# A change to a kernel

A Trainium2 kernel in raw Bass. Each change is traced through the code before it is run; then its result is given, and at the end why.

## The inputs

From the reference program:

~~~python
D_MODEL = 1024
BATCH = 1
SEQ = 512
DEPTH = 1
GRID_W = 64
CTX_LEN = 256
D_MIX = D_MODEL
GLA_WIDTH = D_MIX // 2
GLA_HEADS = 4
GLA_DV = GLA_WIDTH // GLA_HEADS
GLA_DK = GLA_DV // 2
GLA_QK = GLA_HEADS * GLA_DK
GLA_LOWRANK = 16
GLA_TAU = 16.0
GLA_CHUNK = 64
SC_WIDTH = D_MIX - GLA_WIDTH
D_FF = 2816
EPS = 1e-6
COL_K = 0
COL_V = COL_K + GLA_QK
COL_AF = COL_V + GLA_WIDTH
COL_AB = COL_AF + GLA_LOWRANK
COL_Q = COL_AB + GLA_LOWRANK
COL_OG = COL_Q + GLA_QK
COL_SB = COL_OG + GLA_WIDTH
COL_SC = COL_SB + SC_WIDTH
COL_SX = COL_SC + SC_WIDTH
D_IN = COL_SX + SC_WIDTH
POOL_WINDOWS = (2, 4, 8, 16)
N_POOL_GROUPS = len(POOL_WINDOWS)
POOL_WIDTH = D_MODEL
POOL_GROUP = POOL_WIDTH // N_POOL_GROUPS
HEAD_DIM = 64
N_Q_HEADS = D_MODEL // HEAD_DIM
N_KV_HEADS = 2
GQA_GROUP = N_Q_HEADS // N_KV_HEADS
WINDOW = 128
BLOCK = 128
ROPE_DIM = HEAD_DIM // 4
ROPE_THETA = 500000.0
Q_WIDTH = N_Q_HEADS * HEAD_DIM
KV_WIDTH = N_KV_HEADS * HEAD_DIM
CONV_WIDTH = 3
def setup_inputs(seed=0):
    out = dict(first_inputs(seed))
    for name, value in second_inputs(seed + 1).items():
        if name != "x":
            out[name + "_2"] = value
    return out
def setup_inputs(seed=0):
    import zlib
    import numpy as np
    out = dict(_drawn_inputs(seed))
    spreads = {}
    factors = {'b_af': 3.888,
     'b_ab': 5.084,
     'g_head': 3.786,
     'b_sc': 8.0,
     'b_cf': 8.0,
     'attn_norm_2': 2.886,
     'b_gate_2': 3.86,
     'q_norm_2': 8.0,
     'k_norm_2': 8.0,
     'sinks_2': 52.571,
     'conv_b_2': 5.133,
     'ffn_norm_2': 3.351}
    for name, (base, spread) in spreads.items():
        noise = np.random.default_rng([zlib.crc32(name.encode()), seed]).standard_normal(out[name].shape)
        drawn = base * np.exp(spread * noise) if base else spread * noise
        out[name] = jnp.asarray(drawn.astype(out[name].dtype))
    for name, factor in factors.items():
        out[name] = (out[name] * factor).astype(out[name].dtype)
    return out
~~~

## The kernel

This version passes the check below. Parts that the changes do not touch are left out, as marked.

~~~python
import concourse.bass as bass
from concourse import mybir
from contextlib import ExitStack
import numpy as np
F32 = mybir.dt.float32
F32R = mybir.dt.float32r
I32 = mybir.dt.int32
ALU = mybir.AluOpType
ACT = mybir.ActivationFunctionType
AX = mybir.AxisListType
P = 128
D = 1024
T = 512
TC = 256
KT = D // P
# ... lines 16 to 19 left out
ALL_CHUNKS = (T + TC) // P
# ... lines 21 to 53 left out
def shape_constants():
    c = np.zeros((P, CONST_COLS), np.float32)
    put = lambda name, a: c.__setitem__((slice(None), slice(CONST[name], CONST[name] + a.shape[-1])), a)
# ... lines 57 to 84 left out
def two_pi_parts():
    rest, parts = 2 * np.pi, []
    for _ in range(3):
# ... lines 88 to 93 left out
        self.engine, self.semaphore, self.count, self.loop = engine, semaphore, 0, None
# ... lines 95 to 104 left out
def build_program(nc, a, out):
# ... lines 106 to 131 left out
    mod = sb("mod", [P, 48, 2])
# ... lines 133 to 145 left out
    H = region(32, [("h_hi", [P, KT, T], F32R), ("h_lo", [P, KT, T], F32R)], [("result", [P, BLOCKS, D], F32)],
               [("mo2", [P, KT, T], F32)])
    h_hi, h_lo, result, mo2 = H["h_hi"], H["h_lo"], H["result"], H["mo2"]
# ... lines 149 to 155 left out
    with ExitStack() as mix1:
        scope.append(mix1)
        M |= region(16, [("hc_hi", [P, KT, TC], F32R), ("hc_lo", [P, KT, TC], F32R)],
# ... lines 159 to 164 left out
        M |= region(24, [("x_tok", [P, ALL_CHUNKS, D], F32)],
                    [("v_tok", [P, ALL_CHUNKS, 512], F32), ("B", [P, GH, T + TC], F32)],
                    [("mo", [P, KT, T], F32)])
        M |= region(8, [("ctxT", [P, KT, TC], F32)], [("k_ctx", [P, GH, TC], F32), ("s_tmp", [P, 512], F32)], [("oT", [P, GH, T], F32)])
        M |= region(6, [("par_rows", [P, PAR_TILES, P], F32), ("cond_rows", [P, P], F32)], [("al", [33, T + TC], F32), ("gw", [33, 512], F32)],
# ... lines 170 to 198 left out
    ps = ctx.enter_context(nc.psum_tensor("ps", [P, 8, 512], F32))
# ... lines 200 to 209 left out
    ROW_PARTS = [(2, 0, 512), (4, 0, 512), (5, 0, 256), (2, 256, 512), (4, 0, 256), (1, 256, 512)]
    ROW_BANKS = [3, 3, 5, 3, 4, 1]
# ... lines 212 to 218 left out
    def S(name):
        if name not in sems:
            sems[name] = ctx.enter_context(nc.semaphore(name))
        return sems[name]
    def columns(w, first):
        return lambda i: (w[0:D, bass.ds(first + P * i, P)].rearrange("(k p) m -> p k m", p=P), KT)
    def rows(w, first, n):
        return lambda i: (w[bass.ds(i * (n * P), n * P), first:first + 1024 // n].rearrange("(k p) m -> p k m", p=P), n)
    def quarters(w, first):
        return lambda i: (w[first:first + 4 * P, bass.ds(256 * i, 256)].rearrange("(k p) m -> p k m", p=P), 4)
# ... lines 229 to 254 left out
    FIRST, at = {}, 0
    for name, n, _, _ in PHASES:
        FIRST[name] = at
        at += n
    UNITS = at
# ... lines 260 to 263 left out
    PIECE_SLOTS, DOWN_SLOTS, DOWN_FIRST = 5, 2, 24
# ... lines 265 to 272 left out
    def load_ada(engine, n):
        chunk, k = n // 4, 2 * (n % 4)
        place, loaded, _ = ada_place(n)
        engine.dma_start(place, a["w_ada"][k * P:(k + 2) * P, 2048 + 512 * chunk:2560 + 512 * chunk]
                         .rearrange("(k p) m -> p k m", p=P)).then_inc(loaded, 16)
    def pieces_after(u):
        first = {3: 0, 4: 5, 5: 9, 6: 9, 7: 13, 8: 21, 9: DOWN_FIRST}
        return range(first[u], first[u + 1]) if u in first and u + 1 in first else ()
    def load_par_rows(engine, half):
        engine.wait_ge(S("rows_cleared"), 1)
        for name, first, n, src in PAR_LOADS[half::2]:
            r = PAR[name] + first
            engine.dma_start(par_rows[r % P:r % P + n, r // P, :], src).then_inc(S("par_loaded"), 16)
    def squares_of(k):
        return (norm_root, norm_rinv[:, 0:2 * TC].rearrange("p (i t) -> p i t", i=2)) if k == 1 else (norm_acc, norm_sq)
# ... lines 288 to 302 left out
    HEAD_PARTS = [slice(0, QH // 2), slice(QH // 2, QH), slice(QH, NQK)]
# ... lines 304 to 317 left out
    def h_done(i, m):
        if i < 2:
            return S("h_ready"), KT * i + m + 1
        if i >= 3:
            return S("h_ready"), 2 * KT + KT // 2 + KT * (i - 3) + m + 1
        return (S("h_ready_pool"), m // 2 + 1) if m % 2 else (S("h_ready"), 2 * KT + m // 2 + 1)
# ... lines 324 to 327 left out
    def _(sp):
# ... lines 329 to 340 left out
        for i, n in enumerate(PAIR_ORDER):
# ... lines 342 to 347 left out
            elif i == 5:
                sp.dma_start(x_tok[:, CHUNKS:, :], a["ctx"].rearrange("(t p) d -> p t d", p=P)).then_inc(S("ctx_loaded"), 16)
            elif i == 6:
                load_unit(1, 1, columns(w_in, COL_K)(0))
        for name, n, period, source in PHASES:
# ... lines 353 to 357 left out
            if u0 + n <= FIRST["out_s"]:
                for i in range(n):
                    if u0 + i >= 2:
                        load_unit(u0 + i, (u0 + i) % 4, cut(i // 4, i % 4))
                    if u0 + i == 3:
                        sp.wait_ge(S("ada_turned"), 5)
# ... lines 364 to 386 left out
        for n, (k0, k1, t0, t1) in enumerate(OUT_GROUPS):
            sp.wait_ge(S("result_copied"), n + 1)
            cols = slice(k0 * P, k1 * P)
# ... lines 390 to 393 left out
    def _(pool):
# ... lines 395 to 407 left out
        def stream(first, end):
            turns = (end - first) // 4
            with pool.Fori(0, turns) as turn:
                for u in range(first, first + 4):
                    split(turn * 4 + u, u % 4, turn * 16 + 16 * (u // 4 + 1))
            for u in range(first + 4 * turns, end):
# ... lines 414 to 418 left out
        def low_odd():
            for m in range(1, KT, 2):
                pool.wait_ge(S("shifted"), m // 2 + 1)
                pool.tensor_tensor(h_lo[:, m, :], normed(m), h_hi[:, m, :].bitcast(F32), ALU.subtract)\
# ... lines 423 to 430 left out
    def _(pe):
        def triple(dst, lhs_hi, lhs_lo, rhs_hi, rhs_lo, first, last):
            nc.tensor.matmul(dst, lhs_hi, rhs_hi, start=first, stop=False)
            nc.tensor.matmul(dst, lhs_hi, rhs_lo, start=False, stop=False)
            return nc.tensor.matmul(dst, lhs_lo, rhs_hi, start=False, stop=last)
        def wait_unit(u):
            pe.wait_ge(S("lo_split"), u + 1)
        def channels(dst, slot, hi, lo, tiles=range(KT), first=0, last=KT - 1):
            for k in tiles:
                mm = triple(dst, w_hi[:, slot, k * P:(k + 1) * P], w_lo[:, slot, k * P:(k + 1) * P],
                            hi[:, k, :], lo[:, k, :], k == first, k == last)
            return mm
        def tokens(dst, slot, hi, lo, k, k_unit, width, t, first, last):
            return triple(dst, hi[:, k, t * P:(t + 1) * P], lo[:, k, t * P:(t + 1) * P],
                          w_hi[:, slot, k_unit * width:(k_unit + 1) * width],
                          w_lo[:, slot, k_unit * width:(k_unit + 1) * width], first, last)
        def two_units(u, i, banks, before=lambda at: None):
            wait_unit(u)
            for at in range(KT + 4):
                before(at)
                for n in range(2):
                    k = at - 4 * n
                    if at >= 8 and n == 0 or k < 0 or k >= KT:
                        continue
                    if n == 0:
                        pe.wait_ge(*h_done(i, k))
                    elif k == 0:
                        wait_unit(u + 1)
                    mm = channels(ps[:, banks[n], :], (u + n) % 2, h_hi, h_lo, [k])
                    if k == KT - 1:
                        yield mm
        def ada_pair(i):
            n = PAIR_ORDER[i]
            pe.wait_ge(ada_first_loaded[i % FIRST_SLOTS], 16 * (i // FIRST_SLOTS + 1))
            for t in range(KT):
                j = t % 4
                mm = nc.tensor.matmul(ps[32 * j:32 * j + 32, PAIR_BANKS[n], (n % 2) * 256:(n % 2) * 256 + 256], cond_wide[:, t, :],
                                      ada_first[:, i % FIRST_SLOTS, t, :], start=(t < 4), stop=(t >= 4), skip_group_check=True)
            mm.then_inc(S("ada_first_used"), 1)
# ... lines 470 to 472 left out
            if chunk == 0:
                pe.wait_ge(S("proj_copied"), 8)
            for i in range(4):
                mm = nc.tensor.matmul(ps[:, bank, 4 * chunk + i:4 * chunk + i + 1], ada_acc[chunk][:, i * P:(i + 1) * P],
                                      const("ones"), start=True, stop=True)
            mm.then_inc(S("ada_out"), 1)
        def sum_squares(k, n):
            pe.wait_ge(S("norm_added"), added(k, ADDS[k]))
            whole = ADDS[k] == KT - 1
            acc = squares_of(k)[0]
            for t in range(n // P):
                mm = nc.tensor.matmul(ps[:, stat_bank(k), t:t + 1], acc[:, t * P:(t + 1) * P], const("mean"),
                                      start=(t == 0), stop=whole, skip_group_check=True)
            if not whole:
                pe.wait_ge(S("norm_squared"), KT * k + KT)
                for t in range(n // P):
                    mm = nc.tensor.matmul(ps[:, stat_bank(k), t:t + 1], norm_sq[:, (KT - 1) % 2, t * P:(t + 1) * P], const("mean"),
                                          start=False, stop=True, skip_group_check=True)
            mm.then_inc(S("norm_ss"), 1)
        def spread(k, n, done):
            pe.wait_ge(S("norm_inverted"), SUMMED.index(k) + 1)
            for t in range(n // P):
                mm = nc.tensor.matmul(ps[:, stat_bank(k), t * P:(t + 1) * P], token_rinv[:, k, t:t + 1].broadcast_to([P, P]),
                                      const("ident", P), start=True, stop=True)
            mm.then_inc(S(done), 1)
        def sum_tiles(k, bank_free):
            pe.wait_ge(*bank_free)
            for m in range(KT):
                pe.wait_ge(S("norm_squared"), KT * k + m + 1)
                nc.tensor.matmul(ps[:, 7, :], const("mean").broadcast_to([P, P]), norm_sq[:, m % 2, :], start=(m == 0), stop=(m == KT - 1))\
                    .then_inc(S("norm_ss" if m == KT - 1 else "square_used"), 1)
        def turn_inputs(ns):
            for n in ns:
                if n in (0, 4):
                    pe.wait_ge(S(f"x_loaded_{n // 4}"), 16)
                elif n == 8:
                    pe.wait_ge(S("par_loaded"), PAR_DMAS * 16)
                elif n == 10:
                    pe.wait_ge(S("ctx_loaded"), 16)
                if n >= 12:
                    pe.wait_ge(S("ctx_turned"), n - 11)
                elif n >= 4:
                    pe.wait_ge(S("turned_out"), {10: 7, 11: 10}.get(n, n - 3))
                for r in range(4):
                    if n < 8:
                        src = x_tok[:, r, n * P:(n + 1) * P]
                    elif n < 10:
                        if r == 3:
                            continue
                        src = par_rows[:, 3 * (n - 8) + r, :]
                    else:
                        k = 2 * (n - 10) + r // 2
                        src = x_tok[:, CHUNKS + r % 2, k * P:(k + 1) * P]
                    mm = nc.tensor.transpose(ps[:, TURN_BANKS[n], r * P:(r + 1) * P], src, const("ident", P))
                mm.then_inc(S("turned"), 1)
        def turn_row(i):
            pe.wait_ge(S("ada_rows"), i + 1)
            if i == 3:
                pe.wait_ge(S("mod_ready"), 1)
            tiles = range(8 + 4 * i, 12 + 4 * i) if i < 2 else range(2 * (i - 2), 2 * (i - 2) + 2)
            for r, m in enumerate(tiles):
                mm = nc.tensor.matmul(ps[:, ROW_BANKS[i], 2 * m:2 * m + 2], v_tok[:, i, r * P:(r + 1) * P], const("pick", 2), start=True, stop=True)
            if i >= 1:
                mm.then_inc(S("ada_turned"), 1)
        pe.wait_ge(S("consts_loaded"), 32)
        pe.wait_ge(S("cond_loaded"), 32)
        nc.tensor.transpose(ps[:, 5, 0:2 * KT], cond_rows[0:2 * KT, :], cst[0:2 * KT, CONST["ident"]:CONST["ident"] + 2 * KT])\
            .then_inc(S("cond_turned"), 1)
        turn_inputs(range(8))
        pe.wait_ge(S("cond_ready"), 2)
        ada_pair(0)
        ada_pair(1)
        turn_inputs(range(8, 10))
        sum_squares(0, T)
        turn_row(0)
        ada_pair(2)
        spread(0, T, "rinv_ready")
        ada_pair(3)
        turn_row(1)
        ada_pair(4)
# ... lines 553 to 572 stand in the diff
                pe.wait_ge(S("gw_loaded"), 64)
            if c >= 2:
                pe.wait_ge(S("gate_min"), c - 1)
            nc.tensor.matmul(ps[:, 4 + c % 2, :], al[:, c * P:(c + 1) * P], gw[:, :], start=True, stop=True)\
                .then_inc(S("gates_mm"), 1)
        def sums(n):
            c = STATE_ORDER[n]
            if n == 0:
                pe.wait_ge(S("gate_done"), 2)
                pe.wait_ge(S("proj_copied"), 7)
            else:
                pe.wait_ge(S("sums_copied"), n)
            for h in range(GH):
                for d, way in ((0, "upto"), (1, "from")):
                    mm = nc.tensor.matmul(ps[d * DK:(d + 1) * DK, 0, h * P:(h + 1) * P],
# ... lines 588 to 595 stand in the diff
                mm = channels(ps[:, bank, 0:TC], u, hc_hi, hc_lo, [k])
                if k == KT - 1:
                    mm.then_inc(S("units_done"), 1)
        gates(0)
        gates(1)
        wait_unit(2)
        channels(ps[:, 0, :], 0, h_hi, h_lo)
        gates(2)
        gates(3)
        channels(ps[:, 1, 0:TC], 0, hc_hi, hc_lo).then_inc(S("units_done"), 1)
        gates(4)
        gates(5)
        pe.wait_ge(S("mod_ready"), 1)
        pe.wait_ge(S("norm_scaled"), 2 * KT)
        for u in (3, 4):
            wait_unit(u)
            channels(ps[:, 3 + u, :], u % 2, h_hi, h_lo).then_inc(S("units_done"), 1)
            ada_sum(u - 3)
        pe.wait_ge(S("gate_min"), ALL_CHUNKS)
        for i in range(4):
            u = FIRST["v"] + i
            wait_unit(u)
            for kk in range(2):
                k = 2 * i + kk
                for t in range(ALL_CHUNKS):
                    if i == kk == 0 and t in (0, 4):
                        pe.wait_ge(S("proj_copied"), 4 if t == 0 else 12)
                    hi, lo, tt = (h_hi, h_lo, t) if t < CHUNKS else (hc_hi, hc_lo, t - CHUNKS)
                    mm = tokens(ps[:, 2 + t, :], u % 2, hi, lo, k, kk, 512, tt, k == 0, k == KT - 1)
                if kk == 1:
                    mm.then_inc(S("units_done"), 1)
                if 2 <= k < 8:
                    sums(k - 2)
                if k in (2, 4, 6, 7):
                    ada_sum({2: 2, 4: 3, 6: 4, 7: 5}[k])
        def branch(tile, part):
            n, half = part // 2, part % 2
            u = FIRST["branch"] + 4 * tile + n
            if half == 0:
                wait_unit(u)
                if tile >= 1:
                    pe.wait_ge(S("branch_act" if n == 2 else "branch_dve"), (3 * tile, 3 * tile, 2 * tile, 3 * tile - 2)[n] - (n == 0))
                elif n == 0:
                    pe.wait_ge(S("sums_copied"), ALL_CHUNKS)
                elif n == 1:
                    pe.wait_ge(S("mod_ready"), 2)
                elif n == 2:
                    pe.wait_ge(S("v_copied"), 2)
            mm = channels(ps[:, n, :], u % 2, h_hi, h_lo, range(4 * half, 4 * half + 4))
            if half:
                mm.then_inc(S("units_done"), 1)
        def turn_keys(n):
            pe.wait_ge(S("ke_ready"), n + 1)
            if n >= 2:
                pe.wait_ge(S("ket_copied"), n - 1)
            for h in range(GH):
                mm = nc.tensor.transpose(ps[:, 4 + 3 * (n % 2), h * P:(h + 1) * P], g_z[:, n % 2, h * P:(h + 1) * P],
                                         const("ident", P))
            mm.then_inc(S("ke_turned"), 1)
        def states(n, c):
            pe.wait_ge(S("ket_copied"), n + 1)
            if n >= 1:
                pe.wait_ge(S("state_read"), n)
            keys = (g_qe, g_att)[n % 2]
            for h in range(GH):
                mm = nc.tensor.matmul(ps[:, 5, h * P:(h + 1) * P], keys[:, h * P:(h + 1) * P],
                                      v_tok[:, c, h * P:(h + 1) * P], start=True, stop=True)
            mm.then_inc(S("state_mm"), 1)
        branch(0, 0)
        branch(0, 1)
        pe.wait_ge(S("v_copied"), ALL_CHUNKS)
        turn_keys(0)
        for n, c in enumerate(STATE_ORDER):
            if n + 1 < ALL_CHUNKS:
                turn_keys(n + 1)
            states(n, c)
            branch(0, n + 2)
        def level(c, n):
            step = LV * c + n
            z = g_z[:, step % 2, :].rearrange("p (h t) -> p h t", h=GH)
# ... lines 676 to 681 left out
            for h in range(GH):
                for bank, at, half_at in ((4, 0, 1), (5, DK, 0)):
                    zh = z[at:at + DK, h, :]
# ... lines 685 to 694 left out
        def outputs(c):
# ... lines 696 to 698 left out
            for h in range(GH):
                cols = slice(h * P, (h + 1) * P)
# ... lines 701 to 714 left out
        def out_tile(name, m, hi, lo, ready):
            u = FIRST[name] + m // 2
            first = name == "out_s"
            if m % 2 == 0:
                wait_unit(u)
            for k in range(4):
                if m == 0:
                    pe.wait_ge(S("y_ready"), ready + k + 1)
                at = k * 256 + (m % 2) * P
                mm = triple(ps[:, MIX_BANKS[m], :], w_hi[:, u % 2, at:at + P], w_lo[:, u % 2, at:at + P],
                            hi[:, k, :], lo[:, k, :], first and k == 0, not first and k == 3)
            if m % 2:
                mm.then_inc(S("units_done"), 1)
            elif not first:
                mm.then_inc(S("out_done"), 1)
        for c in range(CHUNKS):
            for n in range(LV):
# ... lines 732 to 734 left out
                elif n >= 2:
# ... lines 736 to 757 left out
        sum_squares(2, T)
        spread(2, T, "rinv_spread")
        sum_tiles(3, (S("rinv_ready"), 3))
        def ffn(i, up, down, modulation, between):
# ... lines 762 to 764 left out
            for mm in two_units(f, modulation, (0, 1)):
                mm.then_inc(S("units_done"), 1)
            for r in (2, 3):
                if i == 1:
                    if r == 2:
                        sum_squares(6, T)
                    else:
                        spread(6, T, "rinv_spread")
                wait_unit(f + r)
                channels(ps[:, r, :], (f + r) % 2, h_hi, h_lo).then_inc(S("units_done"), 1)
            with pe.Fori(1, FT // 2) as turn:
                for r in range(4):
# ... lines 777 to 781 left out
                    channels(ps[:, r, :], (f + r) % 2, h_hi, h_lo).then_inc(S("units_done"), 1)
# ... lines 783 to 800 left out
        sum_squares(4, T)
        ada_sum(6)
        ada_sum(7)
        spread(4, T, "rinv_ready")
        def token_units(name, n_k, width, bank, first_wait, after=lambda i: None):
            for i in range(KT // n_k):
                u = FIRST[name] + i
                wait_unit(u)
                for kk in range(n_k):
                    k = n_k * i + kk
                    if first_wait:
                        pe.wait_ge(*h_done(3, k))
                    for t in range(BLOCKS):
                        mm = tokens(ps[:, bank + t, 0:width], u % 2, h_hi, h_lo, k, kk, width, t, k == 0, k == KT - 1)
                mm.then_inc(S("units_done"), 1)
                after(i)
        def token_stats(i):
            if i == 0:
                pe.wait_ge(S("qkv_copied"), 1)
                sum_squares(5, T)
            elif i == 1:
                spread(5, T, "rinv_spread")
# ... lines 823 to 825 left out
        pe.wait_ge(S("rinv_ready"), 6)
        token_units("kv2", 4, 256, 0, False)
        def gate_part(s, part):
# ... lines 829 to 835 left out
            mm = channels(ps[:, s % 2, :], u % 2, h_hi, h_lo, (range(3), range(3, 6), range(6, 8))[part])
# ... lines 837 to 848 left out
        for p in range(8):
# ... lines 850 to 854 left out
            channels(ps[:, 4 + p % 4, :], u % 2, h_hi, h_lo).then_inc(S("units_done"), 1)
# ... lines 856 to 870 left out
        for i in range(2):
            u = FIRST["wpool"] + i
            wait_unit(u)
            for n in range(4):
# ... lines 875 to 878 left out
                for kk in range(2):
                    at = ((g % 2) * 2 + kk) * 256 + m * P
                    mm = triple(ps[:, 4 + n, :], w_hi[:, u % 2, at:at + P], w_lo[:, u % 2, at:at + P],
# ... lines 882 to 885 left out
        def scores(s):
# ... lines 887 to 891 left out
            first = (n - 1 if n else 0) * P
            for i in range(4):
                h = 4 * g + i
                rows = slice((h % 2) * HD, (h % 2) * HD + HD)
                dst = ps[:, 2 + i % 2, (i // 2) * 256 + (0 if n else P):(i // 2) * 256 + 256]
                mm = nc.tensor.matmul(dst, qT[rows, h // 2, n * P:(n + 1) * P], kT[rows, h // 8, first:(n + 1) * P],
                                      start=True, stop=True)
            mm.then_inc(S("scores_mm"), 1)
        def turn_probs(s):
# ... lines 901 to 906 left out
            for i in range(4):
                if i == 2 and s >= 2 and s % 2 == 0:
                    pe.wait_ge(S("share_copied"), s // 2)
                for half in halves(n):
                    at = (i % 2) * 256 + half * P
                    mm = nc.tensor.transpose(ps[:, 4 + i // 2, at:at + P],
# ... lines 913 to 915 left out
        def weigh(s):
# ... lines 917 to 920 left out
            at = (2 * g % 4) * P
            for half in halves(n):
                for odd in range(2):
                    mm = nc.tensor.matmul(ps[odd * HD:(odd + 1) * HD, 6 + g // 2, at:at + 2 * P],
# ... lines 925 to 957 left out
        for half in range(2):
            for m in range(2):
# ... lines 960 to 962 left out
                for k in range(4 * half, 4 * half + 4):
                    if m == 0:
                        pe.wait_ge(S("y2_ready"), k + 1)
                    mm = channels(ps[:, m, :], u % 2, y2_hi, y2_lo, [k])
                if half:
                    mm.then_inc(S("units_done"), 1)
        for m in range(2, KT):
            u = FIRST["out2"] + m
            wait_unit(u)
            channels(ps[:, m, :], u % 2, y2_hi, y2_lo).then_inc(S("units_done"), 1)
# ... lines 973 to 980 left out
        def results(m, i):
# ... lines 982 to 984 left out
            elif (m, i) == (7, 0):
# ... lines 986 to 990 left out
    def _(act):
# ... lines 992 to 996 left out
        def square(k, m, src, wait, n=T):
# ... lines 998 to 1000 left out
            if k in TILED:
                if m >= 2:
                    act.wait_ge(S("square_used"), 7 * TILED.index(k) + m - 1)
                elif k - 1 in SUMMED:
# ... lines 1005 to 1007 left out
            elif m == 0:
# ... lines 1009 to 1011 left out
            elif m >= 3:
# ... lines 1013 to 1035 left out
        def copy_row(i):
            act.wait_ge(S("ada_first_used"), 2 * i + 2 if i < 2 else i + 3)
            bank, first, end = ROW_PARTS[i]
            activate(v_tok[:, i, 0:end - first], ps[:, bank, first:end], ACT.Copy).then_inc(S("ada_rows"), 1)
# ... lines 1040 to 1044 left out
        def x_shifted(m):
            act.wait_ge(S("shift_ready"), m // 2 + 1)
            shifted(0, m, h_hi, lambda m: mod[:, m, 0:1])
        for m in range(4):
            x_shifted(m)
        for i in range(4):
            act.wait_ge(S("turned"), 11 + i)
            activate(ctxT[:, 2 * i:2 * i + 2, :].rearrange("p k t -> p (k t)"), ps[:, TURN_BANKS[10 + i], :], ACT.Copy).then_inc(S("ctx_turned"), 1)
        for m in range(KT):
            square(1, m, lambda m: ctxT[:, m, :], lambda m: act.wait_ge(S("ctx_turned"), m // 2 + 1), TC)
# ... lines 1055 to 1057 left out
        root(1, TC)
# ... lines 1059 to 1066 left out
        for m in range(KT):
            shifted(1, m, hc_hi, lambda m: mod[:, m, 1:2], TC)
        def copy_k(j):
            act.wait_ge(S("units_done"), FIRST["k"] + j + 1)
            bank = 2 - 2 * j
            for i in range(2):
                activate(p2[0:DK, 2 * j + i, :], ps[i * DK:(i + 1) * DK, bank, :], ACT.Copy).then_inc(S("proj_copied"), 1)
                activate(k_ctx[0:DK, 2 * j + i, :], ps[i * DK:(i + 1) * DK, bank + 1, 0:TC], ACT.Copy).then_inc(S("proj_copied"), 1)
# ... lines 1075 to 1079 left out
        activate(al[0:32, T:T + TC], ps[0:32, 1, 0:TC], ACT.Copy).then_inc(S("low_copied"), 1)
# ... lines 1081 to 1182 left out
        for c in range(CHUNKS):
            for n in range(LV):
# ... lines 1185 to 1190 left out
                elif n == 1:
# ... lines 1192 to 1194 left out
                elif n == 2:
# ... lines 1196 to 1210 left out
        def copy_rinv(k, dst):
            act.wait_ge(S("rinv_spread"), {2: 1, 5: 2, 6: 3}[k])
            activate(dst, ps[:, stat_bank(k), :], ACT.Copy).then_inc(S("rinv_ready"), 1)
# ... lines 1214 to 1216 left out
        def modulate(k, i, shift, residual):
# ... lines 1218 to 1220 left out
            for m in range(KT):
                shifted(i, m, h_hi, shift)
        modulate(3, 2, lambda m: mod[:, 24 + m, 0:1], 0)
# ... lines 1224 to 1259 left out
        for m in range(KT):
            act.wait_ge(*x_done(1, m))
            activate(h_hi[:, m, :], xT[:, m, :], ACT.Copy, scale=column("attn_norm_2", m)).then_inc(S("h_hi_ready"), 1)
        for m in range(KT):
            square(5, m, lambda m: xT[:, m, :], lambda m: act.wait_ge(*x_done(1, m)))
        def head_squares(i):
            cols = HEAD_PARTS[i]
            cols = slice(cols.start * HD, cols.stop * HD)
# ... lines 1268 to 1276 left out
        for n, (name, cols) in enumerate((("q2a", slice(0, 512)), ("q2b", slice(512, 1024)))):
# ... lines 1278 to 1306 left out
        for p in range(8):
# ... lines 1308 to 1317 left out
            elif p == 5:
# ... lines 1319 to 1331 left out
        def probs(s):
            n = s // 4
            act.wait_ge(S("max_negated"), s + 1)
            keys = slice(0 if n else P, 2 * P)
# ... lines 1336 to 1373 left out
        for m in range(KT):
            act.wait_ge(*x_done(2, m))
            activate(h_hi[:, m, :], xT[:, m, :], ACT.Copy, scale=column("ffn_norm_2", m)).then_inc(S("h_hi_ready"), 1)
# ... lines 1377 to 1379 left out
        ffn(1, "up2")
        for n, (k0, k1, t0, t1) in enumerate(OUT_GROUPS):
            act.wait_ge(S("result_turned"), n + 1)
            used = (k1 - k0) * (t1 + 1 - t0) * P
            activate(result[:, t0:t1 + 1, k0 * P:k1 * P], ps[:, OUT_BANKS[n], 0:used].rearrange("p (t d) -> p t d", t=t1 + 1 - t0),
                     ACT.Copy).then_inc(S("result_copied"), 1)
    @block.vector
    def _(dve):
        order = Order(dve, S("vector_order"))
        vec = nc.vector
        vec.memset(cond_wide[:, :, :], 0.0).then_inc(S("cond_cleared"), 1)
        vec.memset(par_rows[:, :, :], 0.0).then_inc(S("rows_cleared"), 1)
        vec.memset(small[:, 80:81], 0.0).then_inc(S("f_hi_ready"), 2)
        vec.memset(small[:, 81:82], 0.0).then_inc(S("f_ready"), 2)
        def turned_out(n):
            dve.wait_ge(S("turned"), n + 1)
            bank = TURN_BANKS[n]
            if n < 8:
                dst, src = xT[:, n, :], ps[:, bank, :]
            else:
                dst, src = par[:, 3 * (n - 8) * P:3 * (n - 7) * P], ps[:, bank, 0:3 * P]
            vec.tensor_copy(dst, src).then_inc(S("turned_out"), 1)
        for n in range(8):
            turned_out(n)
        def add_squares(k, n=T):
            for m in range(1, ADDS[k] + 1):
                add_square(k, m, n)
        def add_square(k, m, n):
            dve.wait_ge(S("norm_squared"), KT * k + m + 1)
            if m >= 2:
                dve.wait_ge(S("norm_added"), added(k, m - 1))
            acc, buffers = squares_of(k)
            vec.tensor_tensor(acc[:, 0:n], acc[:, 0:n], buffers[:, m % 2, 0:n], ALU.add).then_inc(S("norm_added"), 1)
        def invert(k, n=T):
            dve.wait_ge(S("norm_rooted"), k + 1)
            if k in TILED:
                vec.reciprocal(norm_rinv[:, :], norm_root[:, :]).then_inc(S("rinv_ready"), 1)
                return
            vec.reciprocal(token_rinv[:, k, 0:n // P], token_root[:, k, 0:n // P]).then_inc(S("norm_inverted"), 1)
        def scaled(i, m, src, scale, n, rinv):
            if m >= 4:
                dve.wait_ge(*h_done(i, m - 4))
            elif i == 1:
                dve.wait_ge(*h_done(0, m + 4))
            vec.scalar_tensor_tensor(normed(m)[:, 0:n], src(m), scale(m), rinv, ALU.mult, ALU.mult)\
                .then_inc(S("norm_scaled"), 1)
        def low_part(i, m, hi, lo, shift, n=T):
            if i >= 2 and m % 2:
                return
            dve.wait_ge(S("h_hi_ready"), KT * i + m + 1)
            vec.scalar_tensor_tensor(lo[:, m, :], normed(m)[:, 0:n], shift(m), hi[:, m, :].bitcast(F32),
                                     ALU.add, ALU.subtract).then_inc(S("h_ready"), 1)
        def modulated(k, i, src, scale, shift, hi, lo, n=T):
            dve.wait_ge(S("rinv_ready"), k + 1)
            rinv = norm_rinv[:, :] if k in TILED else ps[:, stat_bank(k), 0:n]
            for m in range(KT):
                scaled(i, m, src, scale, n, rinv)
                if m >= 1:
                    low_part(i, m - 1, hi, lo, shift, n)
            low_part(i, KT - 1, hi, lo, shift, n)
        add_squares(0)
        for n in range(8, 10):
            turned_out(n)
        vec.memset(gw[:, :], 0.0).then_inc(S("gw_cleared"), 1)
        vec.memset(al[32:33, :], 1.0).then_inc(S("gw_cleared"), 1)
        invert(0)
        def add_bias(tiles, bank):
            return vec.tensor_tensor(mod[:, tiles, :], ps[:, bank, 2 * tiles.start:2 * tiles.stop].rearrange("p (m i) -> p m i", i=2),
                                     column("b_ada", tiles.start, tiles.stop - tiles.start).unsqueeze(2)
                                     .broadcast_to([P, tiles.stop - tiles.start, 2]), ALU.add)
        dve.wait_ge(S("ada_turned"), 1)
        order.done(add_bias(slice(8, 16), ROW_BANKS[0]))
        order.wait()
        for i in range(2):
            ins = vec.scalar_tensor_tensor(scale_in[:, i, :], mod[:, 8:16, i], 1.0, column("g_pre_mix", 0, KT), ALU.add, ALU.mult)
            if i == 0:
                order.done(ins)
        ins.then_inc(S("mod_ready"), 1)
        dve.wait_ge(S("mod_ready"), 1)
        dve.wait_ge(S("rinv_ready"), 1)
# ... lines 1460 to 1476 stand in the diff
            place, loaded, turns = ada_place(n)
            dve.wait_ge(loaded, 16 * turns)
            chunk = n // 4
            acc = ada_acc[chunk][:, :]
            if n % 4 == 0 and 2 <= chunk < 6:
                dve.wait_ge(S("ada_out"), chunk - 1)
            for kk in range(2):
                k = 2 * (n % 4) + kk
                w, s = place[:, kk, :], cond[:, k, 0:1]
                if k == 0:
                    ins = vec.tensor_scalar(acc, w, s, None, ALU.mult)
                else:
                    dve.wait_ge(S("ada_added"), 2 * n + kk)
                    ins = vec.scalar_tensor_tensor(acc, w, s, acc, ALU.mult, ALU.add)
                ins.then_inc(S("ada_added"), 1)
        def late_bias(chunks, bank):
            dve.wait_ge(S("ada_out"), chunks.stop)
            cols = slice(4 * chunks.start, 4 * chunks.stop)
            order.done(vec.tensor_tensor(mod[:, 16 + cols.start:16 + cols.stop, 0], ps[:, bank, cols],
                                         column("b_ada", 16 + cols.start, cols.stop - cols.start), ALU.add))
            order.wait()
        def late_modulation():
            late_bias(slice(0, 6), 1)
            order.done(vec.tensor_tensor(gate_out[:, 0, :], mod[:, 16:24, 0], column("g_post_mix", 0, KT), ALU.mult))
            vec.scalar_tensor_tensor(scale_in[:, 2, :], mod[:, 32:40, 0], 1.0, column("g_pre_ffn", 0, KT), ALU.add, ALU.mult)\
                .then_inc(S("mod_ready"), 1)
        def ffn_gate():
            late_bias(slice(6, 8), 0)
            order.done(vec.tensor_tensor(gate_out[:, 1, :], mod[:, 40:48, 0], column("g_post_ffn", 0, KT), ALU.mult))
            order.wait()
        for c in range(ALL_CHUNKS):
            dve.wait_ge(S("gate_abs"), c + 1)
            vec.tensor_scalar(gate_min[:, c, :], ps[:, 4 + c % 2, :], 0.0, None, ALU.min).then_inc(S("gate_min"), 1)
            ada_piece(c)
        dve.wait_ge(S("proj_copied"), 8)
        vec.tensor_copy(p1[DK:P, :, :], p2[0:DK, :, :]).then_inc(S("p_copied"), 1)
        vec.tensor_copy(k_ctx[DK:P, :, :], k_ctx[0:DK, :, :]).then_inc(S("p_copied"), 1)
        EARLY_KEYS = 18
        for n in range(6, 10):
            ada_piece(n)
        dve.wait_ge(S("gate_min"), ALL_CHUNKS)
        for i in range(2):
            dve.wait_ge(S("gate_log"), i + 1)
            cs = slice(3 * i, 3 * i + 3)
            vec.tensor_tensor(G[:, cs, :], gate_min[:, cs, :], G[:, cs, :], ALU.subtract).then_inc(S("gate_done"), 1)
        dve.wait_ge(S("proj_copied"), 12)
        vec.tensor_copy(p2[DK:P, :, :], p1[0:DK, :, :]).then_inc(S("p_copied"), 1)
        Bc = B[:, :, :].rearrange("p h (c t) -> p h c t", t=P)
        def ends(cs):
            order.done(vec.tensor_copy(dec[0:DK, :, cs], Bc[0:DK, :, cs, P - 1]))
            order.done(vec.tensor_copy(dec[DK:P, :, cs], Bc[DK:P, :, cs, 0]))
            order.wait()
        def ke_offset(n, c):
            if n >= 2:
                dve.wait_ge(S("ke_ready"), n - 1)
            vec.tensor_tensor(g_e[:, n % 2, :].rearrange("p (h t) -> p h t", h=GH), Bc[:, :, c, :],
                              dec[:, :, c:c + 1].broadcast_to([P, GH, P]), ALU.subtract).then_inc(S("ke_offset"), 1)
        def ke(n, c):
            dve.wait_ge(S("ke_decay"), n + 1)
            if n >= 2:
                dve.wait_ge(S("ke_turned"), n - 1)
            e, z = (b[:, n % 2, :].rearrange("p (h t) -> p h t", h=GH) for b in (g_e, g_z))
            if c >= CHUNKS:
                ins = vec.tensor_tensor(z, e, k_ctx[:, :, (c - CHUNKS) * P:(c - CHUNKS + 1) * P], ALU.mult)
            else:
                vec.tensor_tensor(z[0:DK], e[0:DK], p2[0:DK, :, c * P:(c + 1) * P], ALU.mult)
                ins = vec.tensor_tensor(z[DK:P], e[DK:P], p1[DK:P, :, c * P:(c + 1) * P], ALU.mult)
            ins.then_inc(S("ke_ready"), 1)
        def keep_state(n, c):
            dve.wait_ge(S("state_mm"), n + 1)
            fwd = {4: s_tmp[0:DK, :], 5: SS[0:DK, 0, :], 0: SS[0:DK, 1, :], 1: SS[0:DK, 2, :], 2: SS[0:DK, 3, :]}
            bwd = {5: s_tmp[DK:P, :], 4: SS[DK:P, 3, :], 3: SS[DK:P, 2, :], 2: SS[DK:P, 1, :], 1: SS[DK:P, 0, :]}
            todo = ([(fwd[c], ps[0:DK, 5, :])] if c in fwd else []) + ([(bwd[c], ps[DK:P, 5, :])] if c in bwd else [])
            for dst, src in todo:
                ins = vec.tensor_copy(dst, src)
            ins.then_inc(S("state_read"), 1)
        for n in range(10, EARLY_KEYS):
            ada_piece(n)
        dve.wait_ge(S("p_copied"), 3)
        dve.wait_ge(S("sums_copied"), 2)
        ends(slice(CHUNKS, ALL_CHUNKS))
# ... lines 1558 to 1565 left out
        ends(slice(0, CHUNKS))
# ... lines 1567 to 1596 left out
        def take(step):
# ... lines 1598 to 1601 left out
            elif c:
# ... lines 1603 to 1647 left out
        def head_gate(last):
            tok = slice(T - P, T) if last else slice(0, T - P)
# ... lines 1650 to 1658 left out
        def advance(rows, dst, src, c):
            for h in range(GH):
                cols = slice(h * P, (h + 1) * P)
# ... lines 1662 to 1664 left out
        up, down = slice(0, DK), slice(DK, P)
# ... lines 1666 to 1671 left out
        for c in range(CHUNKS):
            for n in range(LV):
# ... lines 1674 to 1681 left out
                elif n == 1:
                    branch_taps(c)
                elif n == 2:
# ... lines 1685 to 1687 left out
                elif n == 3:
# ... lines 1689 to 1704 left out
        def gated_residual(k, r, gate, mo_tile, hs):
            invert(k)
            dve.wait_ge(S("rinv_ready"), k + 1)
            dve.wait_ge(*h_done(hs, KT - 2))
            dve.wait_ge(*h_done(hs, KT - 1))
# ... lines 1710 to 1721 left out
        add_squares(2)
# ... lines 1723 to 1725 left out
        modulated(3, 2, lambda m: xT[:, m, :], lambda m: scale_in[:, 2, m:m + 1], lambda m: mod[:, 24 + m, 0:1], h_hi, h_lo)
        def ffn_pair(i, up, j, s, n):
# ... lines 1728 to 1733 left out
            if i == 0:
# ... lines 1735 to 1737 left out
                for dr, dc in taps:
                    cut = lambda d, n: (slice(max(0, 1 - d), n - max(0, d - 1)), slice(max(0, d - 1), n - max(0, 1 - d)))
# ... lines 1740 to 1747 left out
            else:
                for src, dst, first, sem in ((norm_t, acc, 0, "taps_done"), (norm_sq, f_act[:, s, :], FT, None)):
                    if first:
                        dve.wait_ge(S("centered_val"), n + 1 - FT)
                    for tap, d in ((1, 1), (0, 2)):
                        ins = vec.scalar_tensor_tensor(dst[:, d:], src[:, s, 0:T - d], column("conv_w_2_a", j + (tap * 2 * FT + first)),
# ... lines 1754 to 1794 left out
        turned = 2 * HALF_ROPE
# ... lines 1796 to 1799 left out
        add_squares(4)
        invert(4)
        ffn_gate()
        dve.wait_ge(S("rinv_ready"), 5)
        def plain_low(i, m, gain):
            dve.wait_ge(S("h_hi_ready"), KT * i + m + 1)
            vec.scalar_tensor_tensor(h_lo[:, m, :], xT[:, m, :], column(gain, m), h_hi[:, m, :].bitcast(F32),
# ... lines 1807 to 1816 left out
        add_squares(5)
# ... lines 1818 to 1857 left out
        for p in range(8):
# ... lines 1859 to 1862 left out
            elif p == 7:
# ... lines 1864 to 1895 left out
        def maxima(s):
            n, g = s // 4, s % 4
            keys = slice(0 if n else P, 2 * P)
# ... lines 1899 to 1902 left out
            for i in range(4):
                h = 4 * g + i
                at = (i // 2) * 256
                vec.tensor_tensor_reduce(scores_sb[:, (s % 2) * 4 + i, keys], ps[:, 2 + i % 2, at + keys.start:at + 256],
# ... lines 1907 to 1909 left out
            hs = slice(4 * g, 4 * g + 4)
            vec.tensor_scalar(stat[:, 1, hs], stat[:, 0, hs], -1.0, None, ALU.mult).then_inc(S("max_negated"), 1)
            if g % 2:
                dve.wait_ge(S("max_negated"), s + 1)
                hs = slice(4 * g - 4, 4 * g + 4)
                vec.tensor_tensor(stat[:, 3, hs], sinks[:, hs], stat[:, 1, hs], ALU.add).then_inc(S("sink_offset"), 1)
        def shares(half):
            n, i = half // 2, half % 2
            stat, hs = att_stat[:, n % 2], slice(8 * i, 8 * i + 8)
# ... lines 1919 to 1935 left out
        for s in range(STEPS):
# ... lines 1937 to 1947 left out
            elif s >= 2 and gate_done_in(s - 2) in (6, 7):
                pool_gated(gate_done_in(s - 2))
            for k in {9: (0, 1), 10: (2, 3), 11: (4,), 13: (5,), 14: (6,), 15: (7,)}.get(s, ()):
# ... lines 1951 to 1953 left out
                order.done(attention_gated(slice(k, k + 1), slice(0, 2 * P)))
            if s == STEPS - 2:
                order.wait()
                dve.wait_ge(S("o_scaled"), 2 * BLOCKS - 1)
                attention_gated(slice(0, 4), slice(2 * P, T)).then_inc(S("y2_sum"), 1)
        shares(2 * BLOCKS - 1)
        order.wait()
        order.done(attention_gated(slice(4, KT), slice(2 * P, 3 * P)))
# ... lines 1962 to 1969 left out
        attention_gated(slice(4, KT), slice(3 * P, T)).then_inc(S("y2_sum"), 1)
# ... lines 1971 to 1979 left out
        dve.wait_ge(S("rinv_ready"), 7)
# ... lines 1981 to 1985 left out
MATRICES = {"x": (T, D), "ctx": (TC, D), "w_ada": (D, 6 * D), "w_in": (D, -1), "w_af": (16, -1), "w_ab": (16, -1),
# ... lines 1987 to 2004 left out
~~~

## The check

Each version is built for the chip and then run in the instruction-level simulator with its race detector on. The run must end, and the outputs must be finite and agree with the reference within bounds. A version can fail by a data race, a semaphore race, a deadlock, NaN or inf, wrong values, a read of memory that it has not written, or a refusal by the build. The simulator fills memory that was never written with NaN and refuses most reads of bytes that still belong to an earlier tile.

## Change 1, to the kernel above

~~~diff
--- before.py
+++ after.py
@@ -553,20 +553,7 @@
         ada_pair(5)
         turn_row(2)
         turn_row(3)
-        turn_inputs(range(10, 14))
-        def between_products(at):
-            if at == 2:
-                ada_pair(6)
-            elif at == 3:
-                turn_row(4)
-            elif at == 4:
-                pe.wait_ge(S("ctx_turned"), 4)
-                ada_pair(7)
-                sum_squares(1, TC)
-            elif at == 5:
-                turn_row(5)
-            elif at == 7:
-                spread(1, TC, "rinv_ready")
+        turn_inputs(range(10, 12))
         def gates(c):
             if c == 0:
                 pe.wait_ge(S("low_copied"), 2)
@@ -588,8 +575,30 @@
                                           G[:, c, h * P + d * DK:h * P + (d + 1) * DK], const(way, P), start=True, stop=True)
             mm.then_inc(S("sums_mm"), 1)
         pe.wait_ge(S("turned_out"), 10)
-        for _ in two_units(0, 0, (0, 2), between_products):
-            pass
+        first = lambda n, k: channels(ps[:, 2 * n, :], n, h_hi, h_lo, [k])
+        wait_unit(0)
+        for k in range(4):
+            if k == 2:
+                turn_inputs(range(12, 14))
+            pe.wait_ge(*h_done(0, k))
+            first(0, k)
+        ada_pair(6)
+        ada_pair(7)
+        wait_unit(1)
+        first(1, 0)
+        first(1, 1)
+        sum_squares(1, TC)
+        turn_row(4)
+        first(1, 2)
+        first(1, 3)
+        for k in range(4, KT):
+            if k == 5:
+                turn_row(5)
+            elif k == KT - 1:
+                spread(1, TC, "rinv_ready")
+            pe.wait_ge(*h_done(0, k))
+            first(0, k)
+            first(1, k)
         for k in range(KT):
             pe.wait_ge(*h_done(1, k))
             for u, bank in ((0, 1), (1, 3)):
@@ -1460,17 +1469,23 @@
         x_scaled = lambda m: scaled(0, m, lambda m: xT[:, m, :], lambda m: scale_in[:, 0, m:m + 1], T, ps[:, stat_bank(0), :])
         for m in range(4):
             x_scaled(m)
-        for m in range(KT):
-            if m % 2 == 0:
-                dve.wait_ge(S("ada_turned"), m // 2 + 2)
-                add_bias(slice(m, m + 2), ROW_BANKS[2 + m // 2]).then_inc(S("shift_ready"), 1)
-            low_part(0, m, h_hi, h_lo, lambda m: mod[:, m, 0:1])
-            if m < 4:
-                x_scaled(m + 4)
-            if m == 3:
-                add_squares(1, TC)
-            elif m == 6:
+        def shift_pair(m):
+            dve.wait_ge(S("ada_turned"), m // 2 + 2)
+            add_bias(slice(m, m + 2), ROW_BANKS[2 + m // 2]).then_inc(S("shift_ready"), 1)
+        x_low = lambda m: low_part(0, m, h_hi, h_lo, lambda m: mod[:, m, 0:1])
+        shift_pair(0)
+        shift_pair(2)
+        for m in range(4):
+            x_low(m)
+        for m in range(4, KT):
+            x_scaled(m)
+        add_squares(1, TC)
+        for m in range(4, KT, 2):
+            shift_pair(m)
+            x_low(m)
+            if m == 6:
                 invert(1, TC)
+            x_low(m + 1)
         modulated(1, 1, lambda m: ctxT[:, m, :], lambda m: scale_in[:, 1, m:m + 1], lambda m: mod[:, m, 1:2], hc_hi, hc_lo, TC)
         gate_min = B[:, :, :].rearrange("p h t -> p (h t)").rearrange("p (c n) -> p c n", c=ALL_CHUNKS)
         def ada_piece(n):
~~~

### Trace

1. Hunks in order.
 - PE: `turn_inputs(range(10, 14))` becomes `range(10, 12)`, and `between_products` goes, with its `pe.wait_ge(S("ctx_turned"), 4)`. Touches TURN_BANKS[10..13], `turned`, `ctx_turned`.
 - PE: `two_units(0, 0, (0, 2), ...)` becomes a hand-written order over banks 0 and 2, w slots 0 and 1, with `turn_inputs(12..13)`, `ada_pair(6)`, `ada_pair(7)`, `sum_squares(1)`, `turn_row(4)`, `turn_row(5)` and `spread(1)` at new places.
 - DVE: the loop over m is split into `shift_pair`, `x_low`, `x_scaled`, `add_squares(1)` and `invert(1)`. Touches `ada_turned`, `shift_ready`, `h_ready`, `norm_scaled`, `norm_added`, `norm_inverted`.

2. Are the products still complete? `first(0, k)` covers k = 0..3 and then 4..7 on bank 0. `first(1, k)` covers 0, 1, 2, 3 and then 4..7 on bank 2, slot 1. `channels` sets start at k == 0 and stop at k == 7. `wait_unit(0)` and `wait_unit(1)` stand before first use. The old consumer was `for _ ...: pass`, so no `units_done` increment is lost. `first(1, 0..3)` follows the wait h_ready >= 4. Complete.

3. Do the DVE counts match? `shift_pair(m)` waits for `ada_turned` m//2 + 2: 2, 3, 4, 5 for m = 0, 2, 4, 6. `turn_row(1..5)` brings 1..5. The banks are ROW_BANKS[2..5] = 5, 3, 4, 1, as before. `shift_ready` reaches 2 after the first two pairs, which lets ACT run `x_shifted(0..3)`. `x_low(0..3)` takes h_ready to 4, and x_scaled(4) waits for h_ready >= 1, x_scaled(7) for 4. Each slot's ACT and DVE readers are done, because low_part itself waits on `h_hi_ready`. x_low(4..7) run in order, so h_ready counts 5..8. Closed.

4. Is there a cycle? PE at k = 2 waits for `ctx_turned` 1 and 2. ACT reaches the ctx copies after `x_shifted(0..3)`, which need `shift_ready` 2, that is `ada_turned` 3 from `turn_row(3)`, issued earlier. ACT's copies 0 and 1 need `turned` 11 and 12, from n = 10 and 11, also issued earlier. Copies 2 and 3 need 13 and 14, issued at k = 2 once h_ready reached 2.
 `sum_squares(1)` needs DVE's `add_squares(1)`, which follows x_scaled(7) and ACT's squares. PE is not needed for those beyond the n = 13 transpose.
 `turn_row(4)` needs ACT's copy of row 4, which waits for `ada_first_used` 7, met by `ada_pair(6)`. `turn_row(5)` needs 8, met by `ada_pair(7)`. `spread(1)` before k = 7 needs `invert(1, TC)`, issued after x_low(6), and that asks nothing of PE beyond `turn_row(5)` and the `sum_squares(1)` increment. The ACT calls between the squares and hc_hi are partly left out. No cycle appears in what is printed.

5. The removed wait. The old order was `pe.wait_ge(S("ctx_turned"), 4)`, `ada_pair(7)`, `sum_squares(1, TC)`. Which access did it guard? `sum_squares(1)` waits for `norm_added`, which follows `norm_squared` from ACT's `square(1, m, ...)`. Each square waits for `ctx_turned` m//2 + 1, so m = 7 needs 4, and ADDS plus the norm_squared wait bring that in. The explicit wait was therefore not needed for the sum; it stood for `ada_pair(7)`.

6. Where does `ada_pair(7)` write? `copy_row(5)` waits for `ada_first_used` 5 + 3 = 8, pair 7's own increment, and reads ROW_PARTS[5] = (1, 256, 512). So pair 7 writes bank 1, columns 256..511, in all four 32-partition quadrants.

7. Which bank holds the last ctx transposes? TURN_BANKS is left out, but the waits narrow it. n = 13 waits for `ctx_turned` 2, the read of n = 11, so those two share a bank. n = 11 waits for `turned_out` 10, the read of n = 9; n = 9 follows n = 5.
 The old code wrote bank 0 and bank 2 products and `ada_pair(6)` in bank 4 (ROW_PARTS[4]) before ctx_turned 4, so 13 sits in none of those. Bank 3 collects turned rows and bank 5 holds row 2's product and result. Banks 1, 6 and 7 remain. A wait for exactly 4, directly ahead of the bank 1 write, points to bank 1 for n = 13.

8. Is there another order between ACT's read of n = 13 and `ada_pair(7)` now? The preceding PE waits are `ctx_turned` 2 (before transpose 13), h_ready 3 and 4, and `ada_first_loaded`. h_ready 4 comes from x_low(3), which needs `h_hi_ready` 4, that is x_shifted(3). ACT issues x_shifted(3) before the ctx copies, so it proves nothing about copies 2 and 3. `ada_first_loaded` is a DMA completion whose slot reuse depends on PE's `ada_first_used`, not on ACT's ctx copies.
 `ada_pair(6)` between is only eight matmuls. So `ctx_turned` may be 2 or 3 when pair 7 starts: transpose 13 has filled bank 1, and ACT's `activate(ctxT[:, 6:8, :] ..., ps[:, TURN_BANKS[13], :])` still has to read columns 0..511. The start matmuls of pair 7 overwrite columns 256..511.
 The Trainium skill's page "PSUM — Partial Sum Buffer" says a TensorE write and a ScalarE access to one bank and quadrant at the same time collide, whatever the columns, so the pair needs a semaphore. None remains.

9. Remaining places. `turn_row(4)` writes bank 4 after `ada_rows` 5, past ACT's read of that bank. `turn_row(5)` writes bank 1 after `ada_rows` 6. Bank 2 is free for `first(1, ·)`, since `turn_row(3)` waited for `ada_rows` 4, the last read of row 3 from bank 2. The hc product in bank 1 follows h_ready >= 9, issued by DVE after `add_bias` of bank 1.

10. Weighing: counts and progress hold; the lost `ctx_turned` wait leaves PE's bank 1 write unordered against ACT's read of the last ctx transposes. The bank identity is inferred from the printed waits, the only doubt. The forecast is a report by the race detector, ahead of any value comparison.

Verdict before the run: it fails with a data race (chance of passing: 13 in 100).

### Result

The version failed with a data race.

~~~text
PsumBankConflict: PSUM bank conflict (core 0): PE WRITE(ps) and the earlier Activation READ(ps) both use PSUM bank 1, partitions 0-31, and nothing orders them: the earlier instruction is Activation instruction #35 and engine PE is only synchronized with Activation instructions through #33.
Prior Instruction I-6071 : ACT Activation wait:S[turned]>=14 out=[dt.float32@ctxT_set+1536:[[2048, 128], [1, 512]]] in=[dt.float32@ps_set+512:[[4096, 128], [1, 512]], 0, 1, 0] func=ActivationFunctionType.Copy  update:S[ctx_turned]++1
Current Instruction I-1064 :  PE Matmult wait:S[ada_first_loaded_2]>=32 out=[dt.float32@ps_set+768:[[4096, 32], [1, 256]]] in=[dt.float32@ada_first_set+4096:[[10240, 128], [1, 256]], dt.float32@cond_wide_set:[[256, 128], [1, 32]]] start_tensor_calc=True stop_tensor_calc=False tile_size=(128, 32) tile_position=(0, 0) 
~~~

## Trying a fix

Step 8 found this fault. The writer at ps_set+768 is `ada_pair(7)` (bank 1, column 256); Activation #35, waiting for `turned` 14, is the last ctx copy, and PE is synchronized only through #33. The repair restores the wait for `ctx_turned` 4 directly before that pair.

~~~diff
--- before.py
+++ after.py
@@ -584,4 +584,5 @@
             first(0, k)
         ada_pair(6)
+        pe.wait_ge(S("ctx_turned"), 4)
         ada_pair(7)
         wait_unit(1)
~~~

The fourth `ctx_turned` increment belongs to the reported copy, so the wait orders bank 1. It can be met: transpose 13 stands at k == 2, earlier in PE's order, and the ACT copies need only `x_shifted(0..3)` and `turned` 14. No count changes. The remaining risk is a second conflict from the new order, such as in the left-out `stat_bank(1)`; the sum still follows all ctx copies, so that risk looks small. Chance of passing: 88 in 100.

The patched version passed the check.

The run confirms that the restored wait cures the fault and keeps the new order; the patched version was not run on a chip. It gives up only the overlap of `ada_pair(7)` and what follows on PE with the last two ctx copies. The forecast's "need only `x_shifted(0..3)` and `turned` 14" is too narrow: the copies also follow earlier ACT instructions, some in left-out lines.

## Why change 1 failed

The Trainium skill's PSUM page gives the deciding rule: engines must be kept apart by bank and quadrant. Before the change, the wait in `between_products` did that.

A chip could be harmed: that page says an overlap raises `PSUM_COLLISION` and a colliding read returns wrong data, and a matmul landing first would overwrite unread ctx values. Whether the two would meet in time was not tried on a chip.

The trace in hindsight. The forecast was right. Step 8 decided it: it found `ctx_turned` 2 as the strongest tie between PE and the ctx copies.

Step 7 has a false fact: "The old code wrote bank 0 and bank 2 products and `ada_pair(6)` in bank 4 (ROW_PARTS[4]) before ctx_turned 4". Bank 2's first product, k = 0 at `at == 4`, came after `before(4)`, which held the wait; so that argument does not exclude bank 2. The same step's bank 1 was an inference, since TURN_BANKS is left out; the message settles it. Step 9's freedom of bank 2 also rests on TURN_BANKS; the patched version passes.

To carry over. When a reordering deletes a helper, check each semaphore wait in it against the accesses of every instruction that followed it on that engine, and confirm that some wait ahead of each still orders another engine's conflicting access. In PSUM that means any access to the same bank and quadrant.
